# A change to a kernel

A Trainium2 kernel in Tile. Each change is traced through the code before it is run; then its result is given, and at the end why.

## The inputs

From the reference program:

~~~python
D_MODEL = 1024
BATCH = 1
SEQ = 256
DEPTH = 2
HEAD_DIM = 64
N_HEADS = D_MODEL // HEAD_DIM
N_KV_HEADS = 4
GROUP = N_HEADS // N_KV_HEADS
ROPE_THETA = 10000.0
RMS_EPS = 1e-6
NEG_INF = -1e30
POS_INF = 1e30
IDX_HEADS = 8
IDX_DIM = HEAD_DIM
DSA_TOPK = 256
DSA_Q_BLOCK = 128
CMP_LEN = 32
CMP_STRIDE = 16
CMP_HIDDEN = 256
SLC_LEN = 64
SLC_TOPN = 16
WINDOW = 512
NSA_Q_BLOCK = 64
N_NSA_BRANCH = 3
D_FF = 256 * ((8 * D_MODEL // 3 + 255) // 256)
N_EXPERTS = 8
TOP_K_EXPERTS = 2
D_FF_EXPERT = 7 * D_MODEL // 2
N_A_LAYERS = max(1, DEPTH // 2)
N_B_LAYERS = DEPTH - N_A_LAYERS
N_DENSE_LAYERS = (DEPTH + 1) // 2
N_MOE_LAYERS = DEPTH // 2
A_WIDTHS = (N_HEADS * HEAD_DIM, N_KV_HEADS * HEAD_DIM, N_KV_HEADS * HEAD_DIM, IDX_HEADS * IDX_DIM, IDX_DIM, IDX_HEADS)
A_IN = sum(A_WIDTHS)
B_IN = N_HEADS * HEAD_DIM + N_NSA_BRANCH * N_HEADS
KV_WIDTH = 2 * N_NSA_BRANCH * N_KV_HEADS * HEAD_DIM
kernel_name = 'yoco_dsa_nsa_adaln_moe_trunk'
F32 = jnp.float32
~~~

The reference program's inputs, by name, type and shape:

~~~text
x: float32 [1, 256, 1024]
c: float32 [1, 1024]
positions: int32 [1, 256]
attn_gain: float32 [2, 1024]
ffn_gain: float32 [2, 1024]
w_ada: float32 [2, 1024, 6144]
b_ada: float32 [2, 6144]
a_w_in: float32 [1, 1024, 2120]
a_w_out: float32 [1, 1024, 1024]
b_w_q: float32 [1, 1024, 1072]
b_w_out: float32 [1, 1024, 1024]
kv_gain: float32 [1024]
w_kv_ada: float32 [1024, 2048]
b_kv_ada: float32 [2048]
w_kv: float32 [1024, 1536]
cmp_pe_k: float32 [32, 64]
cmp_w1_k: float32 [2048, 256]
cmp_w2_k: float32 [256, 64]
cmp_pe_v: float32 [32, 64]
cmp_w1_v: float32 [2048, 256]
cmp_w2_v: float32 [256, 64]
ffn_w_gate: float32 [1, 1024, 2816]
ffn_w_up: float32 [1, 1024, 2816]
ffn_w_down: float32 [1, 2816, 1024]
moe_w_router: float32 [1, 1024, 8]
moe_w_gate: float32 [1, 8, 1024, 3584]
moe_w_up: float32 [1, 8, 1024, 3584]
moe_w_down: float32 [1, 8, 3584, 1024]
final_gain: float32 [1024]
~~~

## The kernel

This version passes the check below. Parts that the changes do not touch are left out, as marked.

~~~python
from contextlib import ExitStack
import numpy as np
import concourse.bass as bass
import concourse.tile as tile
from concourse import mybir
from concourse.masks import make_identity
from concourse._compat import with_exitstack
F32 = mybir.dt.float32
F32R = mybir.dt.float32r
BF16 = mybir.dt.bfloat16
I32 = mybir.dt.int32
U32 = mybir.dt.uint32
AF = mybir.ActivationFunctionType
ALU = mybir.AluOpType
AX = mybir.AxisListType
PSUM = bass.MemoryType.PSUM
D = 1024
SEQ = 256
NT = 2
NH = 16
NKV = 4
GRP = 4
HD = 64
IDXH = 8
TOPK = 64
NCMP = 15
DFF = 2816
NE = 8
DFFE = 3584
EPS = 1e-6
NEG = -1e30
SENT = -3e38
CAP = 128
INV_FREQ = np.array([
# ... lines 35 to 40 left out
def trunk(ctx: ExitStack, tc: tile.TileContext, I, out, dbg=None):
    nc = tc.nc
    V, S, G, T = nc.vector, nc.scalar, nc.gpsimd, nc.tensor
    dbg = dbg or {}
    def dump(name, ap):
        if name in dbg:
            nc.sync.dma_start(dbg[name], ap)
    const = ctx.enter_context(tc.tile_pool(name="const", bufs=1))
    small = ctx.enter_context(tc.tile_pool(name="small", bufs=3))
    psum = ctx.enter_context(tc.tile_pool(name="ps", bufs=1, space=PSUM))
    hlp = ctx.enter_context(tc.tile_pool(name="hl", bufs=4))
    rawp = ctx.enter_context(tc.tile_pool(name="raw", bufs=8))
    phA = ctx.enter_context(ExitStack())
    vec = phA.enter_context(tc.tile_pool(name="vec", bufs=3))
    up = phA.enter_context(tc.tile_pool(name="up", bufs=1))
    stAda = ExitStack()
    adap = stAda.enter_context(tc.tile_pool(name="ada", bufs=1))
    def raw_tile():
        return rawp.tile([128, 2048], F32, name="raw")
    def ps_mm():
        return psum.tile([128, 512], F32, name="mm", bufs=4)
    def ps_tp():
        return psum.tile([128, 512], F32, name="tp", bufs=2)
    def ps_y():
        return psum.tile([128, 512], F32, name="y", bufs=2)
    ccol = const.tile([128, 8], F32, name="ccol")
    nc.sync.dma_start(ccol, I["c"].rearrange("o (p j) -> (o p) j", j=8))
    cact = const.tile([128, 8], F32, name="cact")
    S.activation(cact, ccol, AF.Silu)
    identF = const.tile([128, 128], F32, name="identF")
    make_identity(nc, identF)
    identB = const.tile([128, 128], BF16, name="identB")
    make_identity(nc, identB)
    onesF = const.tile([128, 128], F32, name="onesF")
    G.memset(onesF, 1.0)
    h = const.tile([128, NT, D], F32, name="h")
    x_src = I["x"].rearrange("o (t p) d -> p (o t) d", p=128)
    vrow = adap.tile([40, 128], F32, name="vrow")
    nc.scalar.dma_start(vrow[0:16], I["attn_gain"].rearrange("l (k p) -> (l k) p", p=128))
    nc.scalar.dma_start(vrow[16:32], I["ffn_gain"].rearrange("l (k p) -> (l k) p", p=128))
    nc.scalar.dma_start(vrow[32:40], I["kv_gain"].rearrange("(k p) -> k p", p=128))
    brow = adap.tile([112, 128], F32, name="brow")
    nc.sync.dma_start(brow[0:96], I["b_ada"].rearrange("l (k p) -> (l k) p", p=128))
    nc.sync.dma_start(brow[96:112], I["b_kv_ada"].rearrange("(k p) -> k p", p=128))
    grow = adap.tile([128, D], F32, name="grow")
    for i in range(4):
        c0 = (2048, 5120)[i % 2]
        nc.scalar.dma_start(grow[32 * i:32 * i + 1], I["b_ada"][i // 2:i // 2 + 1, c0:c0 + D])
    prow = const.tile([2, 128], I32, name="prow")
    nc.sync.dma_start(prow, I["positions"].rearrange("o (t p) -> (o t) p", p=128))
    invb = const.tile([128, 32], F32, name="invb")
    inv = I["inv_freq"]
    nc.scalar.dma_start(invb, bass.AP(tensor=inv.tensor, offset=inv.offset, ap=[[0, 128], [1, 32]]))
    cb = const.tile([128, 256], F32, name="cb")
# ... lines 95 to 97 left out
    cbB = const.tile([128, 256], BF16, name="cbB")
    V.tensor_copy(cbB, cb)
    tp = ps_tp()
    T.transpose(tp[:, 0:40], vrow, identF[:40, :40])
    gcol = const.tile([128, 40], F32, name="gcol")
    V.tensor_copy(gcol, tp[:, 0:40])
    tp = ps_tp()
    T.transpose(tp[:, 0:112], brow, identF[:112, :112])
    bcol = const.tile([128, 112], F32, name="bcol")
    V.tensor_copy(bcol, tp[:, 0:112])
    def ada(pool, w, col):
        acc = pool.tile([128, 1024], F32, name="acc", bufs=2)
        wv = w.rearrange("(p j) n -> p j n", j=8)
        for j0 in range(0, 8, 2):
            r = raw_tile().rearrange("p (j n) -> p j n", j=2)
            nc.sync.dma_start(r, wv[:, j0:j0 + 2, col:col + 1024])
            for j in range(2):
                cj = cact[:, j0 + j:j0 + j + 1]
                if j0 + j == 0:
                    V.tensor_scalar(acc, r[:, j], cj, None, op0=ALU.mult)
                else:
                    V.scalar_tensor_tensor(acc, r[:, j], cj, acc, op0=ALU.mult, op1=ALU.add)
            yield acc
    def cols(acc, n):
        p = ps_tp()
        for k in range(n // 128):
            T.matmul(p[:, k:k + 1], acc[:, k * 128:(k + 1) * 128], onesF[:, 0:1], start=True, stop=True)
        return p[:, 0:n // 128]
    def as_shift(dst, p, b0):
        V.tensor_tensor(dst, p, b0, op=ALU.add)
    def as_scale(dst, p, b0, g):
        V.scalar_tensor_tensor(dst, p, 1.0, b0, op0=ALU.add, op1=ALU.add)
        V.tensor_tensor(dst, dst, g, op=ALU.mult)
    def to_cols(dst, b0, gain=None):
        def end(acc):
            p = cols(acc, 1024)
            if gain is None:
                as_shift(dst, p, bcol[:, b0:b0 + 8])
            else:
                as_scale(dst, p, bcol[:, b0:b0 + 8], gcol[:, gain:gain + 8])
        return end
    def to_rows(dst, i):
        def end(acc):
            for n in range(2):
                c = slice(n * 512, (n + 1) * 512)
                p = ps_tp()
                T.matmul(p, onesF, acc[:, c], start=True, stop=False)
                T.matmul(p, onesF[32 * i:32 * i + 1, :], grow[32 * i:32 * i + 1, c], start=False, stop=True,
                         tile_position=(32 * i, 0))
                S.copy(dst[:, c], p)
        return end
    ada_jobs = []
    def ada_job(pool, w, col, end):
        def steps():
            for acc in ada(pool, w, col):
                yield
            end(acc)
        ada_jobs.append(steps())
    def fill(n=1):
        while n > 0 and ada_jobs:
            try:
                next(ada_jobs[0])
                n -= 1
            except StopIteration:
                ada_jobs.pop(0)
    def ada_row(pool, w, col, end):
        wv = w.rearrange("(p j) n -> p j n", j=8)
        for n in range(2):
            p = ps_y()
            for j0 in (0, 4):
                r = raw_tile().rearrange("p (j n) -> p j n", j=4)
                nc.sync.dma_start(r, wv[:, j0:j0 + 4, col + n * 512:col + (n + 1) * 512])
                for j in range(4):
                    T.matmul(p[0:1, :], cact[:, j0 + j:j0 + j + 1], r[:, j], start=(j0 + j == 0), stop=(j0 + j == 7))
                yield
            row = pool.tile([1, 512], F32, name="srow", bufs=2)
            S.copy(row, p[0:1, :])
            end(row, n)
    def row_to_cols(dst, b0):
        def end(row, n):
            p = ps_tp()
            for k in range(4):
                T.matmul(p[:, k:k + 1], row[:, k * 128:(k + 1) * 128], onesF[0:1, 0:1], start=True, stop=True)
            as_shift(dst[:, n * 4:n * 4 + 4], p[:, 0:4], bcol[:, b0 + n * 4:b0 + n * 4 + 4])
        return end
    def row_to_rows(dst, i):
        def end(row, n):
            c = slice(n * 512, (n + 1) * 512)
            p = ps_tp()
            T.matmul(p, onesF[0:1, :], row, start=True, stop=False)
            T.matmul(p, onesF[32 * i:32 * i + 1, :], grow[32 * i:32 * i + 1, c], start=False, stop=True,
                     tile_position=(32 * i, 0))
            S.copy(dst[:, c], p)
        return end
    def drain():
        while ada_jobs:
            fill()
    def column(name):
        return const.tile([128, 8], F32, name=name)
    stats = []
    def new_stats():
        stats.append(small.tile([128, NT, 2], F32, name="ss", bufs=2))
        warm = small.tile([128, 1], F32, name="warm", bufs=1)
        S.activation(warm, onesF[:, 0:1], AF.Sqrt)
    def stat(t, n):
        junk = small.tile([128, 512], BF16, name="junk", bufs=1)
        S.activation(junk, h[:, t, n * 512:(n + 1) * 512], AF.Square, accum_out=stats[-1][:, t, n:n + 1])
    def rms(pool, name):
        ss = stats[-1]
        ms = small.tile([128, NT], F32, name="ms", bufs=2)
        rs = small.tile([128, NT], F32, name="rs", bufs=2)
        res = []
        for t in range(NT):
            m = ms[:, t:t + 1]
            V.tensor_tensor(m, ss[:, t, 0:1], ss[:, t, 1:2], op=ALU.add)
            V.tensor_scalar(m, m, 1.0 / D, EPS, op0=ALU.mult, op1=ALU.add)
            S.activation(m, m, AF.Sqrt)
            V.reciprocal(rs[:, t:t + 1], m)
            xn = pool.tile([128, D], F32, name=name)
            V.tensor_scalar(xn, h[:, t], rs[:, t:t + 1], None, op0=ALU.mult)
            res.append(xn)
        return res
    def split(hi, lo, src):
        S.copy(hi, src)
        V.tensor_tensor(lo, src, hi.bitcast(F32), op=ALU.subtract)
    def mod_T(xn, Ac, Bc):
        uh, ul = up.tile([128, 8, SEQ], F32R, name="uh"), up.tile([128, 8, SEQ], F32R, name="ul")
        for kk in range(4):
            p = ps_tp()
            for i in range(2):
                k = kk * 2 + i
                for t in range(NT):
                    T.transpose(p[:, i * 256 + t * 128:i * 256 + (t + 1) * 128], xn[t][:, k * 128:(k + 1) * 128], identF)
            for i in range(2):
                k = kk * 2 + i
                pk = p[:, i * 256:(i + 1) * 256]
                u = small.tile([128, SEQ], F32, name="u", bufs=2)
                S.activation(uh[:, k], pk, AF.Identity, bias=Bc[:, k:k + 1], scale=Ac[:, k:k + 1])
                V.tensor_scalar(u, pk, Ac[:, k:k + 1], Bc[:, k:k + 1], op0=ALU.mult, op1=ALU.add)
                V.tensor_tensor(ul[:, k], u, uh[:, k].bitcast(F32), op=ALU.subtract)
        return uh, ul
    def stream(src, K, n, fills=0):
        sv = src.rearrange("(k p) n -> p k n", p=128)
        step = min(K, 4 if n > 256 else 2048 // n)
        for k in range(0, K, step):
            kn = min(step, K - k)
            rv = raw_tile()[:, 0:kn * n].rearrange("p (k n) -> p k n", k=kn)
            nc.sync.dma_start(rv, sv[:, k:k + kn])
            fill(fills)
            yield k, kn, rv
    HLW = 1024
    def split_parts(rv, kk, n):
        step = max(1, HLW // n)
        for k in range(0, kk, step):
            kn = min(step, kk - k)
            wh = hlp.tile([128, HLW], F32R, name="wh")
            wl = hlp.tile([128, HLW], F32R, name="wl")
            whv = wh[:, 0:kn * n].rearrange("p (k n) -> p k n", k=kn)
            wlv = wl[:, 0:kn * n].rearrange("p (k n) -> p k n", k=kn)
            split(whv, wlv, rv[:, k:k + kn])
            for i in range(kn):
                yield k + i, whv[:, i], wlv[:, i]
    def parts(src, K, n, fills=0):
        for k0, kk, rv in stream(src, K, n, fills):
            for k, wh, wl in split_parts(rv, kk, n):
                yield k0 + k, wh, wl
    def mm3(dst, xh, xl, wh, wl, start, stop):
        T.matmul(dst, xh, wh, start=start, stop=False)
        T.matmul(dst, xl, wh, start=False, stop=False)
        T.matmul(dst, xh, wl, start=False, stop=stop)
    def proj(uh, ul, src, n, K=8, fills=0):
        pt = [ps_mm() for _ in range(NT)]
        for k, wh, wl in parts(src, K, n, fills):
            for t in range(NT):
                s = slice(t * 128, (t + 1) * 128)
                mm3(pt[t][:, 0:n], uh[:, k, s], ul[:, k, s], wh, wl, k == 0, k == K - 1)
        return pt
    def rope(ps, t, nh, dst, pool, dup=False):
        x = ps.rearrange("p (n d) -> p n d", d=HD)
        t1 = pool.tile([128, 512], F32, name="t1", bufs=2)[:, 0:nh * HD].rearrange("p (n d) -> p n d", d=HD)
        t2 = pool.tile([128, 512], F32, name="t2", bufs=1)[:, 0:nh * HD].rearrange("p (n d) -> p n d", d=HD)
# ... lines 279 to 281 left out
        if dup:
            V.tensor_tensor(dst.rearrange("p (n u d) -> p n u d", n=nh, u=2),
                            t1[:, :, None, :].to_broadcast([128, nh, 2, HD]),
                            t2[:, :, None, :].to_broadcast([128, nh, 2, HD]), op=ALU.add)
        else:
            V.tensor_tensor(dst.rearrange("p (n d) -> p n d", d=HD), t1, t2, op=ALU.add)
    def transposes(srcs):
        p = ps_tp()
        for i, s in enumerate(srcs):
            T.transpose(p[:, i * 128:(i + 1) * 128], s, identF)
        return p
    def residual(pt_of, gate, t, n):
        c = slice(n * 512, (n + 1) * 512)
        V.tensor_tensor(pt_of, pt_of, gate[:, c], op=ALU.mult)
        V.tensor_tensor(h[:, t, c], h[:, t, c], pt_of, op=ALU.add)
        stat(t, n)
    w_ada = I["w_ada"]
    Aa0, Ba0, Af0, Bf0 = column("Aa0"), column("Ba0"), column("Af0"), column("Bf0")
    w_in = I["a_w_in"][0]
    IDXC = ((1536, 320), (1856, 264))
    def idx_raw(k0):
        res = []
        for c0, n in IDXC:
            rv = raw_tile()[:, 0:4 * n].rearrange("p (k n) -> p k n", k=4)
            nc.sync.dma_start(rv, w_in[:, c0:c0 + n].rearrange("(k p) n -> p k n", p=128)[:, k0:k0 + 4])
            res.append(rv)
        return res
    wv0 = w_ada[0].rearrange("(p j) n -> p j n", j=8)
    raws = []
    for q in range(2):
        acc = adap.tile([128, 1024], F32, name="acc", bufs=2)[:, 0:512]
        prow_ = ps_y()
        for j0 in range(0, 8, 2):
            r = raw_tile().rearrange("p (i j n) -> p i j n", i=2, j=2)
            for i in range(2):
                c0 = 1024 * (1 - i) + q * 512
                nc.sync.dma_start(r[:, i], wv0[:, j0:j0 + 2, c0:c0 + 512])
            for j in range(2):
                cj = cact[:, j0 + j:j0 + j + 1]
                if j0 + j == 0:
                    V.tensor_scalar(acc, r[:, 0, j], cj, None, op0=ALU.mult)
                else:
                    V.scalar_tensor_tensor(acc, r[:, 0, j], cj, acc, op0=ALU.mult, op1=ALU.add)
                T.matmul(prow_[0:1, :], cj, r[:, 1, j], start=(j0 + j == 0), stop=(j0 + j == 7))
            if q == 0 and j0 == 2:
                for t in range(NT):
                    nc.sync.dma_start(h[:, t], x_src[:, t])
                new_stats()
                for t in range(NT):
                    for n in range(2):
                        stat(t, n)
                xn = rms(vec, "vec")
            if q == 1 and j0 == 0:
                raws.append(idx_raw(0))
        srow = adap.tile([1, 512], F32, name="srow", bufs=2)
        S.copy(srow, prow_[0:1, :])
        p = ps_tp()
        for k in range(4):
            T.matmul(p[:, k:k + 1], acc[:, k * 128:(k + 1) * 128], onesF[:, 0:1], start=True, stop=True)
        for k in range(4):
            T.matmul(p[:, 4 + k:5 + k], srow[:, k * 128:(k + 1) * 128], onesF[0:1, 0:1], start=True, stop=True)
        ks = slice(q * 4, q * 4 + 4)
        as_scale(Aa0[:, ks], p[:, 0:4], bcol[:, 8 + q * 4:12 + q * 4], gcol[:, ks])
        as_shift(Ba0[:, ks], p[:, 4:8], bcol[:, ks])
    raws.append(idx_raw(4))
    uh, ul = mod_T(xn, Aa0, Ba0)
    prowf = const.tile([2, 128], F32, name="prowf")
    V.tensor_copy(prowf, prow)
    tp = ps_tp()
    T.transpose(tp[:, 0:2], prowf, identF[:2, :2])
    pos = const.tile([128, 2], F32, name="pos")
    V.tensor_copy(pos, tp[:, 0:2])
    CC = const.tile([128, NT, HD], F32, name="CC")
    SS = const.tile([128, NT, HD], F32, name="SS")
    MAGIC = 12582912.0
# ... lines 357 to 360 left out
    PI = 3.14159250259399
    ang = const.tile([128, NT, 32], F32, name="ang")
    red = const.tile([128, NT, 32], F32, name="red")
# ... lines 364 to 366 left out
    V.tensor_scalar(red, red, MAGIC, None, op0=ALU.add)
    V.tensor_scalar(red, red, MAGIC, None, op0=ALU.subtract)
# ... lines 369 to 376 left out
    V.tensor_copy(CC[:, :, 32:64], CC[:, :, 0:32])
    dump("CC", CC)
    dump("SS", SS)
    dump("uh0", uh.bitcast(F32))
    dump("ul0", ul.bitcast(F32))
    stA = ExitStack()
    ap_ = stA.enter_context(tc.tile_pool(name="attA", bufs=1))
    iqT = ap_.tile([128, 4, SEQ], F32, name="iqT")
    ikT = ap_.tile([128, SEQ], F32, name="ikT")
    kT = ap_.tile([128, NKV, SEQ], F32, name="kT")
    qT = ap_.tile([128, 8, SEQ], F32, name="qT")
    vA = ap_.tile([128, NT, 256], F32, name="vA")
    iw = ap_.tile([128, NT, IDXH], F32, name="iw")
    riq = [ap_.tile([128, 512], F32, name="rq", bufs=3) for t in range(NT)]
    pts = [[ps_mm() for _ in range(NT)] for _ in IDXC]
    for half in range(2):
        for (c0, n), rv, pt in zip(IDXC, raws[half], pts):
            for k, wh, wl in split_parts(rv, 4, n):
                for t in range(NT):
                    s = slice(t * 128, (t + 1) * 128)
                    k8 = half * 4 + k
                    mm3(pt[t][:, 0:n], uh[:, k8, s], ul[:, k8, s], wh, wl, k8 == 0, k8 == 7)
    for t in range(NT):
        s = slice(t * 128, (t + 1) * 128)
        p0, p1 = pts[0][t], pts[1][t]
        rope(p0[:, 0:320], t, 5, riq[t][:, 0:320], ap_)
        rope(p1[:, 0:192], t, 3, riq[t][:, 320:512], ap_)
        rik = ap_.tile([128, 128], F32, name="rik", bufs=2)
        rope(p1[:, 192:256], t, 1, rik, ap_, dup=True)
        V.tensor_scalar(iw[:, t], p1[:, 256:264], float(IDXH ** -0.5 * HD ** -0.5), None, op0=ALU.mult)
        p = transposes([riq[t][:, i * 128:(i + 1) * 128] for i in range(4)])
        S.copy(iqT[:, :, s], p.rearrange("p (i t) -> p i t", i=4))
        p = transposes([rik])
        S.copy(ikT[:, s], p[:, 0:128])
    selB = [ap_.tile([128, (t + 1) * 128], BF16, name=f"selB{t}") for t in range(NT)]
    for t in range(NT):
        nk = (t + 1) * 128
        sc = ap_.tile([128, SEQ], F32, name="sc", bufs=2)[:, 0:nk]
        for iq in range(2):
            pp = [ps_mm() for _ in range(2)]
            for j in range(2):
                for i in range(2):
                    hs = slice(i * 64, (i + 1) * 64)
                    T.matmul(pp[i][:, j * 256:j * 256 + nk], iqT[hs, iq * 2 + j, t * 128:(t + 1) * 128], ikT[hs, 0:nk],
                             start=True, stop=True)
            for i in range(2):
                rl = ap_.tile([128, 2, SEQ], F32, name="pe", bufs=2)
                S.activation(rl[:, :, 0:nk], pp[i].rearrange("p (j k) -> p j k", j=2)[:, :, 0:nk], AF.Relu)
                for j in range(2):
                    ih = (iq * 2 + j) * 2 + i
                    V.scalar_tensor_tensor(sc, rl[:, j, 0:nk], iw[:, t, ih:ih + 1],
                                           cb[:, 256 - nk:256] if ih == 0 else sc, op0=ALU.mult, op1=ALU.add)
        if t == 1:
            dump("sc1", sc)
        m8 = ap_.tile([128, 8], F32, name="m8", bufs=2)
        for r in range(TOPK // 8):
            V.max(m8, sc)
            V.match_replace(sc, m8, sc, SENT)
        bias = ap_.tile([128, SEQ], F32, name="sc", bufs=2)[:, 0:nk]
        V.tensor_scalar(bias, sc, -1e38, NEG, op0=ALU.is_gt, op1=ALU.mult)
        V.tensor_tensor(selB[t], bias, cb[:, 256 - nk:256], op=ALU.add)
    ga = vec.tile([128, D], F32, name="vec")
    ada_jobs.append(ada_row(adap, w_ada[0], 3072, row_to_cols(Bf0, 24)))
    ada_jobs.append(ada_row(adap, w_ada[0], 2048, row_to_rows(ga, 0)))
    ada_job(adap, w_ada[0], 4096, to_cols(Af0, 32, 16))
    pt = proj(uh, ul, w_in[:, 1024:1536], 512, fills=1)
    for t in range(NT):
        rk = ap_.tile([128, 512], F32, name="rq", bufs=3)
        rope(pt[t][:, 0:256], t, 4, rk, ap_, dup=True)
        S.copy(vA[:, t], pt[t][:, 256:512])
        p = transposes([rk[:, i * 128:(i + 1) * 128] for i in range(4)])
        S.copy(kT[:, :, t * 128:(t + 1) * 128], p.rearrange("p (i t) -> p i t", i=4))
    for n in range(2):
        pt = proj(uh, ul, w_in[:, n * 512:(n + 1) * 512], 512, fills=1)
        for t in range(NT):
            rq = ap_.tile([128, 512], F32, name="rq", bufs=3)
            rope(pt[t], t, 8, rq, ap_)
            p = transposes([rq[:, i * 128:(i + 1) * 128] for i in range(4)])
            S.activation(qT[:, n * 4:(n + 1) * 4, t * 128:(t + 1) * 128], p.rearrange("p (i t) -> p i t", i=4),
                         AF.Copy, scale=0.125)
    def new_o(pool):
        return pool.tile([128, 8, SEQ], F32R, name="uh"), pool.tile([128, 8, SEQ], F32R, name="ul")
    oh, ol = new_o(up)
    for t in range(NT):
        nk = (t + 1) * 128
        ts = slice(t * 128, (t + 1) * 128)
        for gg in range(2):
            po = ps_y()
            for g in (gg * 2, gg * 2 + 1):
                fill()
                pp = [ps_mm()[:, 0:2 * nk].rearrange("p (j k) -> p j k", j=2) for _ in range(2)]
                for j in range(2):
                    for i in range(2):
                        T.matmul(pp[i][:, j], identB, selB[t], start=True, stop=False)
                    for i in range(2):
                        hs = slice(i * 64, (i + 1) * 64)
                        T.matmul(pp[i][:, j], qT[hs, g * 2 + j, ts], kT[hs, g, 0:nk], start=False, stop=True)
                for i in range(2):
                    mx = small.tile([128, 2], F32, name="mx")
                    V.tensor_reduce(mx, pp[i], axis=AX.X, op=ALU.max, negate=True)
                    pe = ap_.tile([128, 2, SEQ], F32, name="pe", bufs=2)
                    sm = small.tile([128, 2], F32, name="sm")
                    for j in range(2):
                        S.activation(pe[:, j, 0:nk], pp[i][:, j], AF.Exp, bias=mx[:, j:j + 1], accum_out=sm[:, j:j + 1])
                    rs = small.tile([128, 2], F32, name="rs2")
                    V.reciprocal(rs, sm)
# ... lines 483 to 485 left out
                    pT = ap_.tile([128, 512], F32, name="pT", bufs=2)
                    S.copy(pT[:, 0:2 * nk], p[:, 0:2 * nk])
                    for j in range(2):
                        c = ((g % 2) * 2 + j) * 128
# ... lines 490 to 493 left out
            pov = po.rearrange("p (i q) -> p i q", i=4)
            gs = slice(gg * 4, gg * 4 + 4)
            S.copy(oh[:, gs, ts], pov)
            V.tensor_tensor(ol[:, gs, ts], pov, oh[:, gs, ts].bitcast(F32), op=ALU.subtract)
    stA.close()
    drain()
    new_stats()
    for n in range(2):
        pt = proj(oh, ol, I["a_w_out"][0][:, n * 512:(n + 1) * 512], 512)
        for t in range(NT):
            residual(pt[t], ga, t, n)
    dump("h0", h)
    uh, ul = mod_T(rms(vec, "vec"), Af0, Bf0)
    dump("uf0", uh.bitcast(F32))
    def gated(pool, pg, pu, n, sgb=2):
        sg = pool.tile([128, 512], F32, name="sg", bufs=sgb)
        S.activation(sg[:, 0:n], pg[:, 0:n], AF.Silu)
        V.tensor_tensor(sg[:, 0:n], sg[:, 0:n], pu[:, 0:n], op=ALU.mult)
        return sg
    def hidden_T(pool, sg, n, hb=2):
        p = transposes([sg[:, i * 128:(i + 1) * 128] for i in range(n // 128)])
        th = pool.tile([128, 4, 128], F32R, name="th", bufs=hb)
        tl = pool.tile([128, 4, 128], F32R, name="tl", bufs=hb)
        pv = p[:, 0:n].rearrange("p (i t) -> p i t", t=128)
        kb = n // 128
        S.copy(th[:, 0:kb], pv)
        V.tensor_tensor(tl[:, 0:kb], pv, th[:, 0:kb].bitcast(F32), op=ALU.subtract)
        return th, tl
    stF = ExitStack()
    fp = stF.enter_context(tc.tile_pool(name="ffn", bufs=1))
    ff = fp.tile([128, NT, D], F32, name="ff")
    wg, wu, wd = I["ffn_w_gate"][0], I["ffn_w_up"][0], I["ffn_w_down"][0]
    gf = vec.tile([128, D], F32, name="vec")
    ga1 = vec.tile([128, D], F32, name="vec")
    gf1 = const.tile([128, D], F32, name="gf1")
    Akv, Bkv, Aa1, Ba1 = column("Akv"), column("Bkv"), column("Aa1"), column("Ba1")
    Af1, Bf1 = column("Af1"), column("Bf1")
    for w, col, end in ((w_ada[0], 5120, to_rows(gf, 1)), (I["w_kv_ada"], 1024, to_cols(Akv, 104, 32)),
                        (I["w_kv_ada"], 0, to_cols(Bkv, 96)), (w_ada[1], 1024, to_cols(Aa1, 56, 8)),
                        (w_ada[1], 0, to_cols(Ba1, 48)), (w_ada[1], 2048, to_rows(ga1, 2)),
                        (w_ada[1], 4096, to_cols(Af1, 80, 24)), (w_ada[1], 3072, to_cols(Bf1, 72)),
                        (w_ada[1], 5120, to_rows(gf1, 3))):
        ada_job(adap, w, col, end)
    def ffn_up(c0, n):
        pg = proj(uh, ul, wg[:, c0:c0 + n], n, fills=1)
        pu = proj(uh, ul, wu[:, c0:c0 + n], n, fills=1)
        return [gated(fp, pg[t], pu[t], n, 6) for t in range(NT)]
    def ffn_down(blocks, last=False):
        ht = [[hidden_T(fp, sg, n, 4) for sg in sgs] for _, n, sgs in blocks]
        c0 = blocks[0][0]
        kb = sum(b[1] for b in blocks) // 128
        for nn in range(2):
            py = [ps_y() for _ in range(NT)]
            for k, wh, wl in parts(wd[c0:c0 + kb * 128, nn * 512:(nn + 1) * 512], kb, 512, fills=1):
                for t in range(NT):
                    th, tl = ht[k // 4][t]
                    mm3(py[t], th[:, k % 4], tl[:, k % 4], wh, wl, k == 0, k == kb - 1)
            for t in range(NT):
                c = slice(nn * 512, (nn + 1) * 512)
                dst = ff[:, t, c]
                if last:
                    V.tensor_tensor(dst, dst, py[t], op=ALU.add)
                    V.tensor_tensor(dst, dst, gf[:, c], op=ALU.mult)
                    V.tensor_tensor(h[:, t, c], h[:, t, c], dst, op=ALU.add)
                    stat(t, nn)
                elif c0 == 0:
                    S.copy(dst, py[t])
                else:
                    V.tensor_tensor(dst, dst, py[t], op=ALU.add)
    chunks = [(c, min(512, DFF - c)) for c in range(0, DFF, 512)]
    pend = []
    for c0, n in chunks:
        cur = (c0, n, ffn_up(c0, n))
        if len(pend) == 2:
            ffn_down(pend)
            pend = []
        pend.append(cur)
    drain()
    new_stats()
    ffn_down(pend, True)
    stF.close()
    dump("h1", h)
    stAda.close()
    stB = ExitStack()
    bp = stB.enter_context(tc.tile_pool(name="attB", bufs=1))
    stC = ExitStack()
    cmp_ = stC.enter_context(tc.tile_pool(name="cmpB", bufs=1))
    xn = rms(vec, "vec")
    kh, kl = mod_T(xn, Akv, Bkv)
    kT = bp.tile([128, NKV, 2, SEQ], F32, name="kT")
    vB = bp.tile([128, NT, 2, 256], F32, name="vB")
    qT = bp.tile([128, 8, SEQ], F32, name="qT")
    w_kv = I["w_kv"]
    peT = {}
    for sfx in "kv":
        perow = cmp_.tile([16, 128], F32, name="perow", bufs=2)
        nc.sync.dma_start(perow, I["cmp_pe_" + sfx].rearrange("(j u) d -> j (u d)", u=2))
        p = ps_tp()
        T.transpose(p[:, 0:16], perow, identF[:16, :16])
        peT[sfx] = cmp_.tile([128, 16], F32, name="peT", bufs=2)
        V.tensor_copy(peT[sfx], p[:, 0:16])
    w2k = cmp_.tile([128, 2, 2, HD], F32, name="w2k")
    w2v = cmp_.tile([128, 2, HD], F32, name="w2v")
# ... lines 597 to 599 left out
    KT2 = [cmp_.tile([128, NKV, SEQ], F32, name=f"KT2{i}") for i in range(2)]
    pt = proj(kh, kl, w_kv[:, 0:512], 512)
    for t in range(NT):
        rk = bp.tile([128, 512], F32, name="rq", bufs=2)
        rope(pt[t][:, 0:256], t, 4, rk, bp, dup=True)
        rv = bp.tile([128, 512], F32, name="rq", bufs=2)
        S.copy(rv.rearrange("p (n u d) -> p n u d", n=4, u=2),
               pt[t][:, 256:512].rearrange("p (n d) -> p n d", d=HD)[:, :, None, :].to_broadcast([128, 4, 2, HD]))
        for kt, src in zip(KT2, (rk, rv)):
            p = transposes([src[:, i * 128:(i + 1) * 128] for i in range(4)])
            pv = p.rearrange("p (i t) -> p i t", i=4)
            S.copy(kt[0:64, :, t * 128:(t + 1) * 128], pv[0:64])
            if t == 0:
                V.tensor_copy(kt[64:128, :, 0:127], pv[64:128, :, 1:128])
            else:
                V.tensor_copy(kt[64:128, :, 127:255], pv[64:128])
    for br in range(2):
        pt = proj(kh, kl, w_kv[:, (br + 1) * 512:(br + 2) * 512], 512)
        for t in range(NT):
            rk = bp.tile([128, 512], F32, name="rq", bufs=2)
            rope(pt[t][:, 0:256], t, 4, rk, bp, dup=True)
            S.copy(vB[:, t, br], pt[t][:, 256:512])
            p = transposes([rk[:, i * 128:(i + 1) * 128] for i in range(4)])
            S.copy(kT[:, :, br, t * 128:(t + 1) * 128], p.rearrange("p (i t) -> p i t", i=4))
    hid = []
    for kt, sfx in zip(KT2, "kv"):
        X = cmp_.tile([128, 16, NKV, NCMP], F32, name="X", bufs=2)
# ... lines 627 to 631 left out
        ph = ps_mm()
        for j0, jn, rv in stream(I["cmp_w1_" + sfx], 16, 256):
            for j in range(j0, j0 + jn):
                T.matmul(ph[0:60, 0:256], X[:, j].rearrange("p g n -> p (g n)"), rv[:, j - j0], start=(j == 0),
                         stop=(j == 15))
        hr = cmp_.tile([60, 256], F32, name="hr", bufs=2)
        S.activation(hr, ph[0:60, 0:256], AF.Gelu_apprx_tanh)
        hid.append(hr)
    uh, ul = mod_T(xn, Aa1, Ba1)
    hidT = []
    for hr in hid:
        p = ps_tp()
        for cbk in range(2):
            T.transpose(p[:, cbk * 64:cbk * 64 + 60], hr[:, cbk * 128:(cbk + 1) * 128], identF[:60, :60])
        hd = cmp_.tile([128, 2, NKV, 32], F32, name="hid", bufs=2)
        G.memset(hd, 0.0)
        V.tensor_copy(hd[:, :, :, 0:15], p[:, 0:128].rearrange("p (c m) -> p c m", c=2)[:, :, 0:60]
                      .rearrange("p c (g n) -> p c g n", g=4))
        hidT.append(hd)
    p = ps_tp()
    for cbk in range(2):
        T.matmul(p[:, 0:128], w2k[:, cbk].rearrange("p u d -> p (u d)"), hidT[0][:, cbk].rearrange("p g n -> p (g n)"),
                 start=(cbk == 0), stop=(cbk == 1))
    kcT = bp.tile([128, NKV, NCMP], F32, name="kcT")
    V.tensor_copy(kcT, p[:, 0:128].rearrange("p (g n) -> p g n", g=4)[:, :, 0:15])
    dump("kcT", kcT)
    VCP = bp.tile([128, NKV, 2, 128], F32, name="VCP")
    G.memset(VCP, 0.0)
    p = ps_tp()
    for g in range(NKV):
        for cbk in range(2):
            hv = cmp_.tile([128, 4, 32], F32, name="hv", bufs=2)
# ... lines 664 to 666 left out
    for hi in range(4):
        rows = slice(hi * 32, hi * 32 + 32)
        V.tensor_copy(VCP[rows, :, hi // 2, (hi % 2) * 64:(hi % 2 + 1) * 64],
                      p[rows, 0:256].rearrange("p (g d) -> p g d", g=4))
    dump("vcp", VCP.rearrange("p g j m -> p (g j) m"))
    stC.close()
    cp = stB.enter_context(tc.tile_pool(name="cp", bufs=1))
    w_q = I["b_w_q"][0]
    sg = bp.tile([128, NT, NH, 3], F32, name="sgate")
    for c0, n, nh in ((0, 512, 8), (512, 256, 4), (768, 304, 4)):
        pt = proj(uh, ul, w_q[:, c0:c0 + n], n)
        for t in range(NT):
            rq = bp.tile([128, 512], F32, name="rq", bufs=2)
# ... lines 680 to 683 left out
            if n == 304:
                gx = small.tile([128, 48], F32, name="gx")
# ... lines 686 to 688 left out
    cbias = cp.tile([128, NT, NCMP], F32, name="cbias")
    valid = cp.tile([128, NT], F32, name="valid")
# ... lines 691 to 697 left out
    pcT = cp.tile([128, NKV, SEQ], F32, name="pcT")
    for t in range(NT):
        ts = slice(t * 128, (t + 1) * 128)
        pp = [ps_mm()[:, 0:120].rearrange("p (r n) -> p r n", r=8) for _ in range(2)]
        for pr in range(8):
            for i in range(2):
                hs = slice(i * 64, (i + 1) * 64)
                T.matmul(pp[i][:, pr], qT[hs, pr, ts], kcT[hs, pr // 2], start=True, stop=True)
        s = cp.tile([128, 2, 8, NCMP], F32, name="scmp", bufs=1)
        for i in range(2):
            V.tensor_tensor(s[:, i], pp[i], cbias[:, t, None, :].to_broadcast([128, 8, NCMP]), op=ALU.add)
        sv = s.rearrange("p i r n -> p (i r) n")
        mx = small.tile([128, 16], F32, name="mx16", bufs=2)
        V.tensor_reduce(mx, sv, axis=AX.X, op=ALU.max)
        V.tensor_tensor(sv, sv, mx[:, :, None].to_broadcast([128, 16, NCMP]), op=ALU.subtract)
        S.activation(sv, sv, AF.Exp)
        sm = small.tile([128, 16], F32, name="sm16", bufs=2)
        V.tensor_reduce(sm, sv, axis=AX.X, op=ALU.add)
        rs = small.tile([128, 16], F32, name="rs16", bufs=2)
# ... lines 717 to 720 left out
        pc = cp.tile([128, 16, 32], F32, name="pc", bufs=1)
# ... lines 722 to 724 left out
        p = transposes([pc[:, g * 4:(g + 1) * 4].rearrange("p i n -> p (i n)") for g in range(4)])
        S.copy(pcT[:, :, ts], p.rearrange("p (g q) -> p g q", g=4))
    oh, ol = new_o(up)
    for t in range(NT):
        nk = (t + 1) * 128
        kbs = t + 1
        ts = slice(t * 128, (t + 1) * 128)
        for gg in range(2):
            po = ps_y()
            for g in (gg * 2, gg * 2 + 1):
                for j in range(2):
# ... lines 736 to 738 left out
                    for i in range(2):
                        T.matmul(pp[i], identB, cbB[:, None, 256 - nk:256].to_broadcast([128, 2, nk]), start=True,
                                 stop=False)
                    for i in range(2):
                        hs = slice(i * 64, (i + 1) * 64)
                        T.matmul(pp[i], qT[hs, pr, ts], kT[hs, g, :, 0:nk], start=False, stop=True)
                    T.matmul(po[:, c:c + 128], VCP[:, g, j], pcT[:, g, ts], start=True, stop=False)
                    for i in range(2):
                        hd = pr * 2 + i
                        mx = small.tile([128, 2], F32, name="mx")
                        V.tensor_reduce(mx, pp[i], axis=AX.X, op=ALU.max, negate=True)
                        pe = cp.tile([128, 2, SEQ], F32, name="pe", bufs=2)
                        sm = small.tile([128, 2], F32, name="sm")
                        for b in range(2):
                            S.activation(pe[:, b, 0:nk], pp[i][:, b], AF.Exp, bias=mx[:, b:b + 1], accum_out=sm[:, b:b + 1])
                        rs = small.tile([128, 2], F32, name="rs2")
                        V.reciprocal(rs, sm)
# ... lines 756 to 759 left out
                        pT = cp.tile([128, 512], F32, name="pT", bufs=2)
                        S.copy(pT[:, 0:2 * nk], p[:, 0:2 * nk])
                        for b in range(2):
                            for kb in range(kbs):
                                o = (b * kbs + kb) * 128
                                T.matmul(po[i * 64:(i + 1) * 64, c:c + 128], vB[:, kb, b, g * 64:(g + 1) * 64],
                                         pT[:, o:o + 128], start=False, stop=(b == 1 and kb == t))
            pov = po.rearrange("p (i q) -> p i q", i=4)
            gs = slice(gg * 4, gg * 4 + 4)
# ... lines 769 to 778 left out
    mp = ctx.enter_context(tc.tile_pool(name="moe", bufs=1))
    stP = ExitStack()
    pre = stP.enter_context(tc.tile_pool(name="pre", bufs=2))
    uT = pre.tile([128, 8, SEQ], F32, name="uT", bufs=1)
    xh = mp.tile([128, NT, D], F32R, name="xh")
    xl = mp.tile([128, NT, D], F32R, name="xl")
    wr = mp.tile([128, 8, NE], F32, name="wr")
    nc.sync.dma_start(wr, I["moe_w_router"][0].rearrange("(k p) e -> p k e", p=128))
    io = mp.tile([128, 256], F32, name="iota")
    G.iota(io, pattern=[[1, 256]], base=0, channel_multiplier=0, allow_small_or_imprecise_dtypes=True)
    tri = mp.tile([128, 128], F32, name="tri")
    G.memset(tri, 1.0)
    G.affine_select(tri, tri, pattern=[[1, 128]], compare_op=ALU.is_gt, fill=0.0, base=0, channel_multiplier=-1)
# ... lines 792 to 805 left out
    sel = mp.tile([128, NT, NE], F32, name="sel")
    gate = mp.tile([128, NT, NE], F32, name="egate")
    rk = mp.tile([128, NT, NE], F32, name="rk")
    for t in range(NT):
# ... lines 810 to 812 left out
        lg = mp.tile([128, NE], F32, name="lg", bufs=2)
# ... lines 814 to 816 left out
        m8 = small.tile([128, 8], F32, name="m8")
        V.max(m8, lg)
        ix = small.tile([128, 8], U32, name="ix")
        V.max_index(ix, m8, lg)
        ixf = small.tile([128, 2], F32, name="ixf")
        V.tensor_copy(ixf, ix[:, 0:2])
        w = small.tile([128, 4], F32, name="w4")
# ... lines 824 to 828 left out
        m0 = small.tile([128, NE], F32, name="m0")
        m1_ = small.tile([128, NE], F32, name="m1")
# ... lines 831 to 845 left out
    cmax = small.tile([128, 1], F32, name="cmax")
    V.tensor_reduce(cmax, p[:, 0:NE], axis=AX.X, op=ALU.max)
    cint = small.tile([128, 1], I32, name="cint")
# ... lines 849 to 852 left out
    yp = ctx.enter_context(tc.tile_pool(name="yp", bufs=1))
    y = yp.tile([128, NT, D], F32, name="y_acc")
    G.memset(y, 0.0)
    def pick(pair, base):
        P = mp.tile([128, NT, 2, CAP], F32R, name="P", bufs=2)
# ... lines 858 to 861 left out
        ehl = [(mp.tile([128, 8, CAP], F32R, name="eh", bufs=3), mp.tile([128, 8, CAP], F32R, name="el", bufs=3))
               for _ in range(2)]
        for kk in range(4):
            p = ps_mm()
            for i in range(2):
# ... lines 867 to 873 left out
                u = small.tile([128, SEQ], F32, name="u", bufs=2)
# ... lines 875 to 879 left out
    def expert(e, P, ehl):
        i = e % 2
        eh, el = ehl[i]
        PT = mp.tile([128, NT, 128], F32R, name="PT", bufs=2)
# ... lines 884 to 890 left out
        gs = small.tile([128, 1], F32, name="gs")
        V.tensor_copy(gs, p[:, 0:1])
        wge, wue, wde = I["moe_w_gate"][0, e], I["moe_w_up"][0, e], I["moe_w_down"][0, e]
        py = [ps_y() for _ in range(2)]
        nch = DFFE // 512
        def up_(ch):
            c = slice(ch * 512, (ch + 1) * 512)
            pgu = []
            for w in (wge, wue):
                pz = ps_mm()
                for k, wh, wl in parts(w[:, c], 8, 512):
                    mm3(pz, eh[:, k], el[:, k], wh, wl, k == 0, k == 7)
                pgu.append(pz)
            return gated(mp, pgu[0], pgu[1], 512)
        def down(ch, sg):
            c = slice(ch * 512, (ch + 1) * 512)
            th, tl = hidden_T(mp, sg, 512)
            for nn in range(2):
                for k, wh, wl in parts(wde[c, nn * 512:(nn + 1) * 512], 4, 512):
                    mm3(py[nn], th[:, k], tl[:, k], wh, wl, ch == 0 and k == 0, ch == nch - 1 and k == 3)
# ... lines 911 to 917 left out
        for nn in range(2):
            yh = mp.tile([128, 512], F32R, name="yh", bufs=1)
            yl = mp.tile([128, 512], F32R, name="yl", bufs=1)
# ... lines 921 to 938 left out
    fin = ctx.enter_context(tc.tile_pool(name="fin", bufs=2))
    fg = I["final_gain"]
    fgb = fin.tile([128, D], F32, name="fgb", bufs=1)
# ... lines 942 to 951 left out
        V.tensor_tensor(xn, xn, fgb, op=ALU.mult)
        nc.sync.dma_start(o_dst[:, t], xn)
_INS = ['x', 'c', 'positions', 'attn_gain', 'ffn_gain', 'w_ada', 'b_ada', 'a_w_in', 'a_w_out', 'b_w_q', 'b_w_out',
# ... lines 955 to 957 left out
def kernel(**inputs):
# ... lines 959 to 962 left out
    for name in _INS + ["inv_freq"]:
        a = INV_FREQ if name == "inv_freq" else np.ascontiguousarray(inputs[name])
        arrays["in_" + name] = a
        aps[name] = nc.dram_tensor("in_" + name, a.shape, mybir.dt.from_np(a.dtype), kind="ExternalInput").ap()
    out = nc.dram_tensor("out_0", (1, SEQ, D), F32, kind="ExternalOutput").ap()
# ... lines 968 to 972 left out
~~~

## The check

Each version is built for the chip and then run in the instruction-level simulator with its race detector on. The run must end, and the outputs must be finite and agree with the reference within bounds. A version can fail by a data race, a semaphore race, a deadlock, NaN or inf, wrong values, a read of memory that it has not written, or a refusal by the build. The simulator fills memory that was never written with NaN and refuses most reads of bytes that still belong to an earlier tile. Tile gives a tile its slot at its first write; tiles of one tag take their slots in the order in which the code first writes them, while other ready work may be reordered; a deadlock over slots is found when the kernel is built. The race detector takes semaphore waits and drains, with what follows from them, as order. Queue order serves between TensorE's matmuls and transposes, except in the row-tile case below; on another engine it does not order a compute instruction's write after an earlier compute instruction's read, whatever the distance. It also counts as data races, when nothing orders them, two engines on one PSUM bank and 32-partition quadrant, reads included; two matmuls from different row tiles of one tiling mode into one bank and quadrant; and two Pool instructions in which different Q7 cores both read or both write the same 16 partitions, the cores being counted from each operand's start partition. A wait on an engine's compute instruction covers its earlier compute instructions. Most reads of SBUF or PSUM bytes last written under another tensor's name are refused, padding included.

## Change 1, to the kernel above

~~~diff
--- before.py
+++ after.py
@@ -73,6 +73,12 @@
     make_identity(nc, identB)
     onesF = const.tile([128, 128], F32, name="onesF")
     G.memset(onesF, 1.0)
+    cz = const.tile([128, 8, 32], F32, name="cz")
+    G.memset(cz, 0.0)
+    V.tensor_copy(cz[:, :, 0], cact)
+    e0 = const.tile([128, 32], F32, name="e0")
+    G.memset(e0, 0.0)
+    G.memset(e0[:, 0:1], 1.0)
     h = const.tile([128, NT, D], F32, name="h")
     x_src = I["x"].rearrange("o (t p) d -> p (o t) d", p=128)
     vrow = adap.tile([40, 128], F32, name="vrow")
@@ -160,7 +166,7 @@
                 n -= 1
             except StopIteration:
                 ada_jobs.pop(0)
-    def ada_row(pool, w, col, end):
+    def ada_row(pool, w, col, bias, end):
         wv = w.rearrange("(p j) n -> p j n", j=8)
         for n in range(2):
             p = ps_y()
@@ -168,27 +174,34 @@
                 r = raw_tile().rearrange("p (j n) -> p j n", j=4)
                 nc.sync.dma_start(r, wv[:, j0:j0 + 4, col + n * 512:col + (n + 1) * 512])
                 for j in range(4):
-                    T.matmul(p[0:1, :], cact[:, j0 + j:j0 + j + 1], r[:, j], start=(j0 + j == 0), stop=(j0 + j == 7))
+                    T.matmul(p[32 * j:32 * j + 32, :], cz[:, j0 + j], r[:, j], start=(j0 == 0),
+                             stop=(j0 == 4 and (j < 3 or bias is None)), tile_position=(0, 32 * j))
                 yield
-            row = pool.tile([1, 512], F32, name="srow", bufs=2)
-            S.copy(row, p[0:1, :])
+            if bias is not None:
+                b = slice(32 * bias, 32 * bias + 1)
+                T.matmul(p[96:128, :], e0[b], grow[b, n * 512:(n + 1) * 512], start=False, stop=True,
+                         tile_position=(32 * bias, 96))
+            row = pool.tile([128, 512], F32, name="srow", bufs=2)
+            S.copy(row, p)
             end(row, n)
-    def row_to_cols(dst, b0):
+    def row_to_cols(dst, b0, gain=None):
+        def end(row, n):
+            ns = slice(n * 4, n * 4 + 4)
+            b = bcol[:, b0 + n * 4:b0 + n * 4 + 4]
+            p = cols(row, 512)
+            if gain is None:
+                as_shift(dst[:, ns], p, b)
+            else:
+                as_scale(dst[:, ns], p, b, gcol[:, gain + n * 4:gain + n * 4 + 4])
+        return end
+    def row_to_rows(dst):
         def end(row, n):
             p = ps_tp()
-            for k in range(4):
-                T.matmul(p[:, k:k + 1], row[:, k * 128:(k + 1) * 128], onesF[0:1, 0:1], start=True, stop=True)
-            as_shift(dst[:, n * 4:n * 4 + 4], p[:, 0:4], bcol[:, b0 + n * 4:b0 + n * 4 + 4])
+            T.matmul(p, onesF, row, start=True, stop=True)
+            S.copy(dst[:, n * 512:(n + 1) * 512], p)
         return end
-    def row_to_rows(dst, i):
-        def end(row, n):
-            c = slice(n * 512, (n + 1) * 512)
-            p = ps_tp()
-            T.matmul(p, onesF[0:1, :], row, start=True, stop=False)
-            T.matmul(p, onesF[32 * i:32 * i + 1, :], grow[32 * i:32 * i + 1, c], start=False, stop=True,
-                     tile_position=(32 * i, 0))
-            S.copy(dst[:, c], p)
-        return end
+    def ada_pe(pool, w, col, end, bias=None):
+        ada_jobs.append(ada_row(pool, w, col, bias, end))
     def drain():
         while ada_jobs:
             fill()
@@ -309,20 +322,17 @@
     wv0 = w_ada[0].rearrange("(p j) n -> p j n", j=8)
     raws = []
     for q in range(2):
-        acc = adap.tile([128, 1024], F32, name="acc", bufs=2)[:, 0:512]
-        prow_ = ps_y()
+        p = ps_y()
         for j0 in range(0, 8, 2):
             r = raw_tile().rearrange("p (i j n) -> p i j n", i=2, j=2)
             for i in range(2):
                 c0 = 1024 * (1 - i) + q * 512
                 nc.sync.dma_start(r[:, i], wv0[:, j0:j0 + 2, c0:c0 + 512])
-            for j in range(2):
-                cj = cact[:, j0 + j:j0 + j + 1]
-                if j0 + j == 0:
-                    V.tensor_scalar(acc, r[:, 0, j], cj, None, op0=ALU.mult)
-                else:
-                    V.scalar_tensor_tensor(acc, r[:, 0, j], cj, acc, op0=ALU.mult, op1=ALU.add)
-                T.matmul(prow_[0:1, :], cj, r[:, 1, j], start=(j0 + j == 0), stop=(j0 + j == 7))
+            for i in range(2):
+                for j in range(2):
+                    g = 64 * i + 32 * j
+                    T.matmul(p[g:g + 32, :], cz[:, j0 + j], r[:, i, j], start=(j0 == 0), stop=(j0 == 6),
+                             tile_position=(0, g))
             if q == 0 and j0 == 2:
                 for t in range(NT):
                     nc.sync.dma_start(h[:, t], x_src[:, t])
@@ -333,13 +343,14 @@
                 xn = rms(vec, "vec")
             if q == 1 and j0 == 0:
                 raws.append(idx_raw(0))
-        srow = adap.tile([1, 512], F32, name="srow", bufs=2)
-        S.copy(srow, prow_[0:1, :])
+        srow = adap.tile([128, 512], F32, name="srow", bufs=2)
+        S.copy(srow, p)
         p = ps_tp()
-        for k in range(4):
-            T.matmul(p[:, k:k + 1], acc[:, k * 128:(k + 1) * 128], onesF[:, 0:1], start=True, stop=True)
-        for k in range(4):
-            T.matmul(p[:, 4 + k:5 + k], srow[:, k * 128:(k + 1) * 128], onesF[0:1, 0:1], start=True, stop=True)
+        for i in range(2):
+            hs = slice(64 * i, 64 * i + 64)
+            for k in range(4):
+                T.matmul(p[:, i * 4 + k:i * 4 + k + 1], srow[hs, k * 128:(k + 1) * 128], onesF[hs, 0:1], start=True,
+                         stop=True)
         ks = slice(q * 4, q * 4 + 4)
         as_scale(Aa0[:, ks], p[:, 0:4], bcol[:, 8 + q * 4:12 + q * 4], gcol[:, ks])
         as_shift(Ba0[:, ks], p[:, 4:8], bcol[:, ks])
@@ -383,7 +394,6 @@
     ap_ = stA.enter_context(tc.tile_pool(name="attA", bufs=1))
     iqT = ap_.tile([128, 4, SEQ], F32, name="iqT")
     ikT = ap_.tile([128, SEQ], F32, name="ikT")
-    kT = ap_.tile([128, NKV, SEQ], F32, name="kT")
     qT = ap_.tile([128, 8, SEQ], F32, name="qT")
     vA = ap_.tile([128, NT, 256], F32, name="vA")
     iw = ap_.tile([128, NT, IDXH], F32, name="iw")
@@ -435,10 +445,11 @@
         bias = ap_.tile([128, SEQ], F32, name="sc", bufs=2)[:, 0:nk]
         V.tensor_scalar(bias, sc, -1e38, NEG, op0=ALU.is_gt, op1=ALU.mult)
         V.tensor_tensor(selB[t], bias, cb[:, 256 - nk:256], op=ALU.add)
+    kT = ap_.tile([128, NKV, SEQ], F32, name="iqT")
     ga = vec.tile([128, D], F32, name="vec")
-    ada_jobs.append(ada_row(adap, w_ada[0], 3072, row_to_cols(Bf0, 24)))
-    ada_jobs.append(ada_row(adap, w_ada[0], 2048, row_to_rows(ga, 0)))
-    ada_job(adap, w_ada[0], 4096, to_cols(Af0, 32, 16))
+    ada_pe(adap, w_ada[0], 3072, row_to_cols(Bf0, 24))
+    ada_pe(adap, w_ada[0], 2048, row_to_rows(ga), 0)
+    ada_pe(adap, w_ada[0], 4096, row_to_cols(Af0, 32, 16))
     pt = proj(uh, ul, w_in[:, 1024:1536], 512, fills=1)
     for t in range(NT):
         rk = ap_.tile([128, 512], F32, name="rq", bufs=3)
~~~

### Trace

1. The hunks, in order.
- Constants: new SBUF tiles `cz` [128,8,32] and `e0` [128,32] in `const`; Pool memsets, one DVE copy from `cact`.
- `ada_row` gains `bias`; its matmuls write four 32-partition column tiles of the `y` bank; an optional bias matmul at `tile_position=(32 * bias, 96)`; `srow` grows to [128,512].
- `row_to_cols` uses `cols(row, 512)` and takes a gain; `row_to_rows` is one `onesF` matmul; `ada_pe` wraps the job.
- `q` loop: `acc` and the DVE chain go; four column-tile groups go into `p = ps_y()`.
- After the `q` loop body: `srow` [128,512]; eight matmuls from `srow[hs]` with `hs` 0:64 or 64:128 into one `tp` tile.
- `kT` moves below the indexer and takes the tag `iqT`.
- Three jobs go through `ada_pe`; `Af0` now uses tag `y` rather than `acc`.

2. Constants. `G.memset(cz, 0.0)` writes all of `cz`; `V.tensor_copy(cz[:, :, 0], cact)` then writes column 0 of each of the 8 blocks, on another engine, so Tile places a semaphore. `G.memset(e0, 0.0)` and `G.memset(e0[:, 0:1], 1.0)` both start at partition 0 over 128 partitions. Could two Q7 cores write the same 16 partitions? Core k gets partitions 16k..16k+15 in both, so no partition changes core. Both tiles are wholly written under their own names before any matmul reads them. Growth is 1024 + 128 bytes per partition in `const` and none per partition for `srow` (2048 bytes either way, times 2 slots); the `kT` retag frees 4096 bytes.

3. The `q` loop matmuls, q = 0. `r[:, 0]` holds columns 1024:1536 (scale), `r[:, 1]` columns 0:512 (shift).
- j0 = 0: (i,j) = (0,0),(0,1),(1,0),(1,1) give g = 0, 32, 64, 96, all `start=True`, weights `cz[:, 0]`, `cz[:, 1]`, each [128,32].
- j0 = 2, 4: the same four, `start=False`. j0 = 6: `stop=True`.
Does a later `start=True` clear an earlier group's bits? The Trainium skill, page "PSUM — Partial Sum Buffer", states that the first matmul of a group clears the bank only on the quadrants it writes. Each group has M = 32 and its own quadrant, so g = 32 leaves g = 0 intact. All four use row position 0 with K = 128, so they are column tiles of one row tile, and queue order serves. Every partition of `p` is written: row g holds the partial sum, rows g+1..g+31 hold zeros from the zero columns of `cz`. `S.copy(srow, p)` therefore reads no unwritten PSUM. Rows 0 and 32 hold the even and odd parts of the scale; rows 64 and 96 those of the shift.

4. The column sums after it:
`T.matmul(p[:, i * 4 + k:i * 4 + k + 1], srow[hs, k * 128:(k + 1) * 128], onesF[hs, 0:1], start=True, stop=True)` with `p = ps_tp()`, one bank.
- i = 0, k = 0..3: operands start at partition 0, K = 64, M = 128; output columns 0..3, partitions 0:128.
- i = 1, k = 0..3: operands start at partition 64, K = 64, M = 128; output columns 4..7, partitions 0:128 of the same tile.
The Trainium skill, page "TensorE: Matmul & The Clock Gate", states that the row of the tile position follows the start partition of the operands. So i = 0 runs in row tile 0 and i = 1 in row tile 64, both in the 64-row by 128-column mode. The values would be right: rows 0+32 sum into columns 0:4 for `as_scale`, rows 64+96 into columns 4:8 for `as_shift`.

5. Is anything placed between (i=0, k=3) and (i=1, k=0)? They are neighbours on TensorE. Their inputs are `srow` and `onesF`, both ready before i = 0 starts, so no new wait arises there. No other engine reads `p` between them: `as_scale` comes after all eight. Tile gives two TensorE instructions queue order only, and the check does not accept queue order across row tiles. It counts two matmuls from different row tiles of one tiling mode into one bank and quadrant as a race. The PSUM page agrees that different row tiles may not use one bank at the same time, and reports silently wrong sums at one or two columns. All four quadrants of the bank are shared here. The removed code did not have this: its first four matmuls used K = 128 and the last four K = 1 at partition 0. The indexer code shows the separation that is missing, with `pp[i]` a separate `ps_mm()` tile for each `hs`. This is a PSUM bank conflict at q = 0, present on every schedule.

6. Could the build stop earlier? `tile_position=(0, g)` matches output partitions g:g+32 for g = 0, 32, 64, 96, and operands starting at 0. The bias matmul is used in one job, once for each n, with bias = 0: `e0[0:1]` is [1,32], `grow[0:1, ...]` is [1,512], position (0, 96), output `p[96:128, :]`. Row 0 and column 96 match the operands. All operands are F32 in SBUF, outputs F32 in PSUM within one bank.

7. `ada_row` flags. For n = 0: j0 = 0 starts quadrants 0..3; j0 = 4 stops j = 0..2, and j = 3 stops only without a bias. With bias 0 the last matmul adds `grow[0]` into row 96 and zeros into 97..127, then stops. It sits in row tile 0 in a different mode from the K = 128 matmuls, so the rule of step 5 does not apply. `grow[0:1]` is written by the DMA for i = 0, columns 2048:3072 of layer 0, which fits `ga`. `cols(row, 512)` sums all 128 rows with K = 128; `row_to_rows` does the same into every partition. `gcol[:, 16:24]` and `bcol[:, 32:40]` equal the old `to_cols(Af0, 32, 16)`.

8. Slots of tag `y` (2). Each job has 4 yields, 12 in all, as before (4 + 4 + 4). The three `proj` calls give 2 fills each, 6 in all; attention gives 8. Fill 6 leaves job 2 with n = 0 written, not copied. Fill 7 comes before `po` is first written: it copies n = 0 and opens n = 1. At any time one `po` and one job tile are live, since a job copies its tile out before it opens the next. Fill 9 opens job 3 while the second `po` awaits its first write and the first `po` has been copied. Two slots suffice. The first write of `po` lies in lines left out; it is not relied on.

9. `kT` under tag `iqT`, one slot, both [128,4,256] F32. The last read of `iqT` is the indexer matmul at t = 1; the first write of `kT` is `S.copy(kT[:, :, t * 128:(t + 1) * 128], ...)` afterwards, and t = 0, 1 cover all columns. Those indexer matmuls depend on nothing from the k/v projection, so the release arrives without a cycle. The second `kT` lives in `bp`, a different pool.

10. Weighing. Steps 2, 3 and 6 to 9 close; the small risk is a builder refusal of the column-96 positions. The conflict of step 5 is certain on every schedule and is met in the first `q` trip, before any other new risk. The forecast is a data race on the `tp` bank between row tiles 0 and 64.

Verdict before the run: it fails with a data race (chance of passing: 4 in 100).

### Result

The version failed with a data race.

~~~text
PsumBankConflict: PSUM bank conflict (core 0): PE WRITE(tp_195) and the earlier PE WRITE(tp_195) both use PSUM bank 0, partitions 0-31, and nothing orders them: the earlier instruction is PE instruction #22 and engine PE is only synchronized with PE instructions through #18. PSUM collision: two Tensor Engine matmuls from different row tiles (stationary operands at SBUF partitions 0 and 64, tiling mode 64x128) write the same PSUM bank quadrant (partitions 0-127 and 0-127) without ordering. The PE array runs different row tiles of one tiling mode concurrently; on trn2 this is NRT error 1004 (PSUM_COLLISION) at 4 or more fp32 columns per matmul and silently wrong sums at 1-2 columns.
Prior Instruction I-199 :  PE Matmult out=[dt.float32@tp_195_set+3:[[512, 128], [1, 1]]] in=[dt.float32@onesF_93_set:[[128, 64], [1, 1]], dt.float32@srow_193_set+384:[[512, 64], [1, 128]]] start_tensor_calc=True stop_tensor_calc=True tile_size=(64, 128) tile_position=(0, 0) 
Current Instruction I-200 :  PE Matmult out=[dt.float32@tp_195_set+4:[[512, 128], [1, 1]]] in=[dt.float32@onesF_93_set+8192:[[128, 64], [1, 1]], dt.float32@srow_193_set+32768:[[512, 64], [1, 128]]] start_tensor_calc=True stop_tensor_calc=True tile_size=(64, 128) tile_position=(64, 0) 
~~~

## Trying a fix

Step 5 found this fault: I-199 writes column 3 of `tp_195` from `srow[0:64]` (tile_position 0), I-200 column 4 from `srow[64:128]` (position 64), one bank and mode 64x128, PE synchronized only through #18. A repair must give each row tile its own bank.

~~~diff
--- before.py
+++ after.py
@@ -346,13 +346,13 @@
         srow = adap.tile([128, 512], F32, name="srow", bufs=2)
         S.copy(srow, p)
-        p = ps_tp()
+        pc = [ps_tp() for _ in range(2)]
         for i in range(2):
             hs = slice(64 * i, 64 * i + 64)
             for k in range(4):
-                T.matmul(p[:, i * 4 + k:i * 4 + k + 1], srow[hs, k * 128:(k + 1) * 128], onesF[hs, 0:1], start=True,
+                T.matmul(pc[i][:, k:k + 1], srow[hs, k * 128:(k + 1) * 128], onesF[hs, 0:1], start=True,
                          stop=True)
         ks = slice(q * 4, q * 4 + 4)
-        as_scale(Aa0[:, ks], p[:, 0:4], bcol[:, 8 + q * 4:12 + q * 4], gcol[:, ks])
-        as_shift(Ba0[:, ks], p[:, 4:8], bcol[:, ks])
+        as_scale(Aa0[:, ks], pc[0][:, 0:4], bcol[:, 8 + q * 4:12 + q * 4], gcol[:, ks])
+        as_shift(Ba0[:, ks], pc[1][:, 0:4], bcol[:, ks])
     raws.append(idx_raw(4))
     uh, ul = mod_T(xn, Aa0, Ba0)
~~~

Two live `tp` tiles occupy two banks, so the two row tiles never meet in one. The pair fills both slots of the tag, but every earlier `tp` tile has been copied by VectorE, and `as_scale` and `as_shift` free the pair before the next `q` trip, so no cycle forms. PSUM stays at eight banks. The remaining risks are the column-96 bias matmul and small rounding shifts in the top-k choice, neither yet run. Chance of passing: 85 in 100.

The patched version passed the check.

The run confirms that with one `tp` tile per `hs` no conflict remains and the column-96 bias matmul stays in bounds; the patched version was not run on a chip. This cures the fault: the two row tiles may still overlap, in separate banks. The sentence that a repair must give each row tile its own bank was too strict: a wait between the two groups, or one row tile for both, would also meet the rule. It gives up the spare `tp` slot while both tiles are live. The `kT` retag and the three `ada_pe` jobs passed with the rest, not tested alone.

## Why change 1 failed

The rule that decides the case stands in the Trainium skill, page "PSUM — Partial Sum Buffer": different row tiles may not use one PSUM bank at the same time, and software has to keep them apart. Before the change K = 128 and K = 1, both starting at partition 0, kept these matmuls off two row tiles of one mode. The fault is real on a chip: at one column per matmul the page reports silently wrong sums.

The trace in hindsight. Step 5 decided it, from the row tiles derived in step 4. Step 8 holds: fills 1-4 run job 1 and fills 5-8 run job 2, so fill 9, at g = 2, copies out the last tile of job 2 and opens job 3. No line stands between `po = ps_y()` and the first `fill()` of its `g` loop except the loop's header, so the second `po` is still unwritten there, whatever the left-out lines hold. Step 1 is wrong in placing the `srow` lines "After the `q` loop body": they stand inside it, after the `j0` loop, and run once in each `q` trip, as step 10 takes it. The result settles step 10's doubt: the build accepted the column-96 positions. Step 10 is wrong that the conflict is met before any other new risk, since the kernel is built, and those positions are accepted or refused, before it is run. The patched version, which keeps those positions, the `kT` retag and the `y` slot use, passed in the simulator.

To carry over. When matmuls of one tiling mode take operands whose start partitions put them in different row tiles, check whether their outputs share a PSUM bank and quadrant with only queue order between them; different columns of one tile do not separate row tiles.
